# A change to a kernel

A Trainium2 kernel in Tile for eight cores. Each change is traced through the code before it is run; then its result is given, and at the end why.

## The inputs

From the reference program:

~~~python
D_MODEL = 2048
BATCH = 1
SEQ = 256
DEPTH = 2
N_MIXERS = 3
N_CONV_LAYERS = len(range(0, DEPTH, N_MIXERS))
N_GLA_LAYERS = len(range(1, DEPTH, N_MIXERS))
N_RET_LAYERS = len(range(2, DEPTH, N_MIXERS))
NORM_EPS = 1e-6
D_FF = -(-8 * D_MODEL // (3 * 256)) * 256
CONV_WIDTH = 3
GLA_HEADS = 4
GLA_KEY_DIM = D_MODEL // 2
GLA_DK = GLA_KEY_DIM // GLA_HEADS
GLA_DV = D_MODEL // GLA_HEADS
GLA_GATE_RANK = 16
GLA_GATE_TAU = 16.0
GLA_CHUNK = 64
GLA_IN_WIDTH = 2 * GLA_KEY_DIM + 2 * D_MODEL + GLA_GATE_RANK
RET_HEADS = 8
RET_DK = D_MODEL // RET_HEADS
RET_VALUE_FACTOR = 2
RET_V_WIDTH = RET_VALUE_FACTOR * D_MODEL
RET_DV = RET_V_WIDTH // RET_HEADS
RET_CHUNK = 128
RET_IN_WIDTH = 2 * D_MODEL + 2 * RET_V_WIDTH
ROPE_BASE = 10000.0
kernel_name = "hybrid_conv_gla_retention_trunk"
_drawn_inputs = setup_float32
def setup_float32(seed: int = 0) -> dict:
    key = jax.random.key(0)
    ks = jax.random.split(key, 17)
    f32 = jnp.float32
    nrm = lambda k, shape, scale: jax.random.normal(k, shape, f32) * scale
    D = D_MODEL
    return {
        "x": nrm(ks[0], (BATCH, SEQ, D), 1.0),
        "norm_mix": 1.0 + nrm(ks[1], (DEPTH, D), 0.02),
        "norm_ffn": 1.0 + nrm(ks[2], (DEPTH, D), 0.02),
        "norm_final": 1.0 + nrm(ks[3], (D,), 0.02),
        "conv_w_in": nrm(ks[4], (N_CONV_LAYERS, D, 3 * D), D ** -0.5),
        "conv_w": nrm(ks[5], (N_CONV_LAYERS, CONV_WIDTH, D), CONV_WIDTH ** -0.5),
        "conv_w_out": nrm(ks[6], (N_CONV_LAYERS, D, D), D ** -0.5),
        "gla_w_in": nrm(ks[7], (N_GLA_LAYERS, D, GLA_IN_WIDTH), D ** -0.5),
        "gla_w_gate2": nrm(ks[8], (N_GLA_LAYERS, GLA_GATE_RANK, GLA_KEY_DIM), GLA_GATE_RANK ** -0.5),
        "gla_b_gate": nrm(ks[9], (N_GLA_LAYERS, GLA_KEY_DIM), 0.1),
        "gla_norm": 1.0 + nrm(ks[10], (N_GLA_LAYERS, GLA_DV), 0.02),
        "gla_w_out": nrm(ks[11], (N_GLA_LAYERS, D, D), D ** -0.5),
        "ret_w_in": nrm(ks[12], (N_RET_LAYERS, D, RET_IN_WIDTH), D ** -0.5),
        "ret_w_out": nrm(ks[13], (N_RET_LAYERS, RET_V_WIDTH, D), RET_V_WIDTH ** -0.5),
        "ffn_w_in": nrm(ks[14], (DEPTH, D, 2 * D_FF), D ** -0.5),
        "ffn_w_out": nrm(ks[15], (DEPTH, D_FF, D), D_FF ** -0.5),
    }
def setup_float32(seed=0):
    import zlib
    import numpy as np
    out = dict(_drawn_inputs(seed))
    spreads = {}
    factors = {'norm_ffn': 3.257, 'norm_final': 2.943, 'gla_b_gate': 3.414, 'gla_norm': 7.026}
    for name, (base, spread) in spreads.items():
        noise = np.random.default_rng([zlib.crc32(name.encode()), seed]).standard_normal(out[name].shape)
        drawn = base * np.exp(spread * noise) if base else spread * noise
        out[name] = __import__('jax').numpy.asarray(drawn.astype(out[name].dtype))
    for name, factor in factors.items():
        out[name] = (out[name] * factor).astype(out[name].dtype)
    return out
def setup_inputs():
    return {k: jnp.asarray(v).astype(jnp.bfloat16) for k, v in setup_float32(0).items()}
~~~

## The kernel

This version passes the check below.

~~~python
import concourse.bass as bass
from concourse import mybir
from concourse.masks import make_identity
BF = mybir.dt.bfloat16
F32 = mybir.dt.float32
U8 = mybir.dt.uint8
A = mybir.AluOpType
ACT = mybir.ActivationFunctionType
AX = mybir.AxisListType
G = [list(range(8))]
EPS = 1e-6
DI = mybir.DependencyInfo
WARM0 = 24
D0, D1 = 4, 6
W1, W2, W3, W7, W8, W9, W10 = 0, 24, 10, 0, 0, 0, 44
ALL = ("core_a", "core_b", "hbm")
HEAD = ("core_a", "core_b")
def input_shard_spec():
    return {
        "norm_ffn": (None, ALL),
        "norm_final": (ALL,),
        "conv_w": (None, None, ALL),
        "conv_w_out": (None, None, ALL),
        "gla_w_gate2": (None, None, HEAD),
        "gla_b_gate": (None, HEAD),
        "gla_norm": (None, "hbm"),
        "gla_w_out": (None, None, ALL),
        "ffn_w_out": (None, ALL, None),
    }
def kernel(tc, ins, outs):
    nc = tc.nc
    out = outs[0]
    V, S, P, T = nc.vector, nc.scalar, nc.gpsimd, nc.tensor
    pid = nc.sync.partition_id()
    head = pid // 2
    vhead = nc.vector.partition_id() // 2
    with (
        tc.sbuf_pool(name="const", bufs=1) as cp,
        tc.sbuf_pool(name="wts", bufs=1) as wp,
        tc.sbuf_pool(name="ovl", bufs=1) as op,
        tc.sbuf_pool(name="act", bufs=2) as ap,
        tc.psum_pool(name="ps", bufs=4) as pp,
        tc.psum_pool(name="px", bufs=3) as px,
        tc.psum_pool(name="pw", bufs=1) as pw,
        tc.manual_schedule(engines={mybir.EngineType.PE, mybir.EngineType.DVE, mybir.EngineType.Activation}),
    ):
        def mm_tile():
            return pp.tile([128, 512], F32, name="mm")
        def ax_tile(dt=F32):
            return px.tile([128, 512 if dt == F32 else 1024], dt, name="ax")
        wq = []
        depth = [8]
        def wload(out, in_):
            i = nc.sync.dma_start(out=out, in_=in_)
            d = depth[0]
            if len(wq) >= d:
                tc.add_manual_dep(i.ins, wq[-d].ins.name, DI(mybir.DependencyClass.Sync, mybir.DependencyReason.DATA), reason="bounded prefetch")
            wq.append(i)
        x_ap = ins["x"][0]
        xin = [ap.tile([128, 2048], BF, name=f"xin{h}", tag="big", bufs=4) for h in range(2)]
        nc.sync.dma_start(out=xin[0][:], in_=x_ap[0:128, :])
        vecs = cp.tile([64, 128], BF, name="vecs")
        V.memset(vecs[:], 0.0)
        warm_b = cp.tile([128, 128], BF, name="warm_b")
        V.memset(warm_b[:], 0.0)
        ident = cp.tile([128, 128], BF, name="ident")
        make_identity(nc, ident[:])
        vrow = lambda a, n: vecs[a:a + n, :]
        S.dma_start(out=vrow(0, 16), in_=ins["norm_mix"][0].rearrange("(k p) -> k p", p=128))
        S.dma_start(out=vrow(18, 4), in_=ins["norm_ffn"].rearrange("l (k p) -> (l k) p", p=128))
        S.dma_start(out=vrow(22, 6), in_=ins["conv_w"][0].rearrange("w (k p) -> (w k) p", p=128))
        warm_ps = pw.tile([128, 512], F32, name="warm_ps")
        def warm(n):
            for _ in range(n):
                T.matmul(warm_ps[:, 0:128], warm_b[:], warm_b[:], start=True, stop=True)
        cw = ins["conv_w_in"][0].rearrange("(k p) (g n) -> p k g n", p=128, g=3)
        CK = [2, 2, 2, 2, 2, 2, 2, 2]
        wci = []
        k0 = 0
        for i, n in enumerate(CK):
            t = op.tile([128, n, 3, 256], BF, name=f"wci{i}", offset=k0 * 1536)
            for j in range(n):
                wload(t[:, j], cw[:, k0 + j, :, bass.ds(pid * 256, 256)])
                wci.append(t[:, j])
            k0 += n
            if i == 1:
                wload(xin[1][:], x_ap[128:256, :])
        vecs2 = cp.tile([64, 128], BF, name="vecs2")
        V.memset(vecs2[:], 0.0)
        xo = cp.tile([128, 2, 256], BF, name="xo")
        wload(xo[:], x_ap[:, bass.ds(pid * 256, 256)].rearrange("(h p) c -> p h c", p=128))
        wco = op.tile([128, 16, 256], BF, name="wco", offset=24576)
        wsrc = ins["conv_w_out"][0].rearrange("(k p) n -> p k n", p=128)
        for q in range(4):
            wload(wco[:, q * 4:q * 4 + 4, :], wsrc[:, q * 4:q * 4 + 4, :])
        def load_ffn_in(l):
            w = ins["ffn_w_in"][l].rearrange("(k p) n -> p k n", p=128)
            res = []
            for b, (c0, n, kk) in enumerate(((0, 256, 4 >> l), (256, 448, 2 >> l))):
                t = wp.tile([128, 16, 2 * n], BF, name=f"wfi{b}")
                for q in range(16 // kk):
                    for g in range(2):
                        wload(t[:, q * kk:(q + 1) * kk, g * n:(g + 1) * n], w[:, q * kk:(q + 1) * kk, bass.ds(pid * 704 + 5632 * g + c0, n)])
                res.append(t)
            return res
        def load_ffn_out(l):
            wo = wp.tile([128, 5, 2048], BF, name="wfo")
            src = ins["ffn_w_out"][l]
            n = 1024 >> l
            for k in range(5):
                for q in range(2048 // n):
                    wload(wo[:, k, q * n:(q + 1) * n], src[k * 128:k * 128 + 128, q * n:(q + 1) * n])
            w5 = wp.tile([128, 2048], BF, name="wfo5")
            if l == 0:
                V.memset(w5[64:128, :], 0.0)
            else:
                wload(w5[64:128, :], src[640:704, :])
            wload(w5[0:64, :], src[640:704, :])
            return [wo[:, k, :] for k in range(5)] + [w5[:]]
        depth[0] = D0
        wfi_0 = load_ffn_in(0)
        nc.sync.dma_start(out=vecs2[0:2, :], in_=ins["norm_mix"][1, bass.ds(pid * 256, 256)].rearrange("(k p) -> k p", p=128))
        nc.sync.dma_start(out=vecs2[4:6, :], in_=ins["gla_norm"][0].rearrange("(k p) -> k p", p=128))
        gfin = cp.tile([128, 256], BF, name="gfin")
        nc.sync.dma_start(out=gfin[:], in_=ins["norm_final"][:].partition_broadcast(128))
        wg2 = wp.tile([128, 256], BF, name="wg2")
        V.memset(wg2[:], 0.0)
        nc.sync.dma_start(out=wg2[0:16, :], in_=ins["gla_w_gate2"][0])
        nc.sync.dma_start(out=wg2[16:17, :], in_=ins["gla_b_gate"][0:1, :])
        wfo_0 = load_ffn_out(0)
        gw = ins["gla_w_in"][0].rearrange("(k p) n -> p k n", p=128)
        wvz = op.tile([128, 16, 272], BF, name="wvz", offset=8192)
        depth[0] = D1
        wload(wvz[:, :, 256:272], gw[:, :, 6144:6160])
        for q in range(8):
            ks = slice(q * 2, q * 2 + 2)
            wload(wvz[:, ks, 0:256], gw[:, ks, bass.ds(pid * 256 + 2048, 256)])
        wqk = op.tile([128, 16, 256], BF, name="wqk", offset=0)
        gqk = gw[:, :, 0:2048].rearrange("p k (g a c) -> p k g a c", g=2, a=4)
        for q in range(8):
            ks = slice(q * 2, q * 2 + 2)
            wload(wqk[:, ks, :], gqk[:, ks, bass.ds(pid % 2, 1), bass.ds(head, 1), :])
        wr = op.tile([128, 16, 256], BF, name="wr", offset=16896)
        for q in range(8):
            ks = slice(q * 2, q * 2 + 2)
            wload(wr[:, ks, :], gw[:, ks, bass.ds(pid * 256 + 4096, 256)])
        wgo = op.tile([128, 16, 256], BF, name="wgo", offset=25088)
        wsrc2 = ins["gla_w_out"][0].rearrange("(k p) n -> p k n", p=128)
        for q in range(8):
            ks = slice(q * 2, q * 2 + 2)
            wload(wgo[:, ks, :], wsrc2[:, ks, :])
        depth[0] = D1
        wfi_1 = load_ffn_in(1)
        wfo_1 = load_ffn_out(1)
        ones_f = cp.tile([128, 128], F32, name="ones_f")
        V.memset(ones_f[:], 1.0)
        ones_b = cp.tile([128, 128], BF, name="ones_b")
        V.memset(ones_b[:], 1.0)
        eps = cp.tile([128, 1], F32, name="eps")
        V.memset(eps[:], EPS)
        S.preload_act_table_set("natural_log_exp_and_others")
        ident_f = cp.tile([128, 128], F32, name="ident_f")
        sel = cp.tile([128, 4, 128], F32, name="sel")
        mk = cp.tile([128, 128], F32, name="mk")
        mask = cp.tile([128, 128], U8, name="mask")
        ssq8s = [cp.tile([128, 128], F32, name=f"ssq8_{i}") for i in range(8)]
        attsb = [cp.tile([128, 128], BF, name=f"att{h}") for h in range(2)]
        k0sb = [cp.tile([128, 2, 128], BF, name=f"k0{h}") for h in range(2)]
        zsb = [cp.tile([128, 128], BF, name=f"z{h}") for h in range(2)]
        hid = [cp.tile([128, 6, 128], BF, name=f"hid{h}") for h in range(2)]
        ubuf = cp.tile([128, 2, 258], F32, name="ubuf")
        P.memset(ubuf[:, :, 0:2], 0.0)
        for t in ssq8s + attsb + k0sb:
            P.memset(t[:], 0.0)
        for t in hid:
            P.memset(t[:, 5, :], 0.0)
        P.memset(sel[:], 1.0)
        P.affine_select(out=sel[:], in_=sel[:], compare_op=A.is_ge, fill=0.0, base=0,
                        pattern=[[-2, 4], [0, 128]], channel_multiplier=1)
        P.affine_select(out=sel[:], in_=sel[:], compare_op=A.is_ge, fill=0.0, base=1,
                        pattern=[[2, 4], [0, 128]], channel_multiplier=-1)
        P.affine_select(out=mk[:], in_=ones_f[:], compare_op=A.is_ge, fill=0.0, base=0,
                        pattern=[[1, 128]], channel_multiplier=-1)
        for t in zsb:
            P.memset(t[:], 1.0)
        ssq_i = [0]
        warm(WARM0)
        vps = ax_tile(BF)
        T.transpose(vps[:, 0:64], vecs[:], ident[0:64, 0:64])
        vec = cp.tile([128, 64], F32, name="vec")
        V.tensor_copy(vec[:], vps[:, 0:64])
        vc = lambda i: vec[:, i:i + 1]
        hT0 = [ap.tile([128, 16, 128], BF, name=f"hT0{h}", tag="big", bufs=4) for h in range(2)]
        def x_transpose(h):
            for q in range(4):
                ps = ax_tile(BF)
                for j in range(4):
                    T.transpose(ps[:, j * 128:(j + 1) * 128], xin[h][:, (q * 4 + j) * 128:(q * 4 + j + 1) * 128], ident[:])
                if q == 2 or (q == 0 and h == 1):
                    for j in range(4):
                        k = q * 4 + j
                        S.activation(hT0[h][:, k, :], ps[:, j * 128:(j + 1) * 128], ACT.Copy, scale=vc(k))
                else:
                    V.tensor_tensor(hT0[h][:, q * 4:q * 4 + 4, :], ps[:, 0:512].rearrange("p (k s) -> p k s", k=4),
                                    vec[:, q * 4:q * 4 + 4].unsqueeze(2).broadcast_to([128, 4, 128]), op=A.mult)
        R = cp.tile([128, 2, 128], F32, name="R")
        R2 = cp.tile([128, 2, 128], F32, name="R2")
        ssx = [ap.tile([128, 1], F32, name="ssx") for h in range(2)]
        xdg = [ap.tile([128, 128], F32, name="dg", tag="f512", bufs=4) for h in range(2)]
        def x_sq(h):
            junk = ap.tile([128, 2048], BF, name="junk", tag="a2a", bufs=2)
            S.activation(junk[:], xin[h][:], ACT.Square, accum_out=ssx[h][:])
            V.tensor_scalar(xdg[h][:], ident[:], ssx[h][:], None, op0=A.mult)
        def x_norm(h):
            ps = ax_tile()
            T.matmul(ps[:, 0:128], ones_f[:], xdg[h][:], start=True, stop=True)
            ln = ap.tile([128, 129], F32, name="ln", bufs=2)
            S.activation(ln[:, 0:128], ps[:, 0:128], ACT.Ln, bias=eps[:], scale=1.0 / 2048)
            S.activation(R[:, h, :], ln[:, 0:128], ACT.Exp, scale=-0.5)
            S.activation(R2[:, h, :], ln[:, 0:128], ACT.Exp, scale=-1.0)
        def gather(h, mine, recv, kind="m"):
            with tc.collective(replica_groups=G, shared_outs=[recv], sems=1, stream=f"{kind}{h}") as cc:
                i = cc.remote_dma_broadcast_einops(recv, mine, remote_sem=cc.sems[0], repeat="R p f -> S p R f")
                cc.wait_inc(cc.sems[0], i, acquire=[recv])
        def pub_main(h, xn, gi, vv):
            mine = ap.tile([128, 2, 128], BF, name="mine", bufs=4)
            for j in range(2):
                V.tensor_scalar(mine[:, j, :], xn[:, j, :], vv(gi + j), None, op0=A.mult)
            recv = ap.tile([128, 8, 256], BF, name="recv", tag="recv", bufs=4)
            gather(h, mine[:].rearrange("p j s -> p (j s)"), recv[:])
            sq = ap.tile([128, 2, 128], BF, name="sq", bufs=4)
            S.activation(sq[:], xn[:], ACT.Square)
            return recv, sq
        def ssq_pe(sq):
            ps = ax_tile()
            for j in range(2):
                T.matmul(ps[:, 0:128], ones_b[:], sq[:, j, :], start=(j == 0), stop=(j == 1))
            t = ap.tile([1, 128], F32, name="ssqr", bufs=4)
            V.tensor_copy(t[:], ps[0:1, 0:128])
            return t
        def pub_ssq(h, sq):
            t = ssq_pe(sq)
            s8 = ssq8s[ssq_i[0]]
            ssq_i[0] += 1
            with tc.collective(replica_groups=G, shared_outs=[s8[0:8, :]], sems=1, stream=f"q{h}") as cc:
                i = cc.remote_dma_broadcast_einops(s8[0:8, :], t[:], remote_sem=cc.sems[0], repeat="R p f -> S (R p) f")
                cc.wait_inc(cc.sems[0], i, acquire=[s8[0:8, :]])
            return s8
        def rnorm(s8):
            ps = ax_tile()
            T.matmul(ps[:, 0:128], ones_f[:], s8[:], start=True, stop=True)
            T.matmul(ps[:, 128:129], s8[:], ones_f[:, 0:1], start=True, stop=True)
            ln = ap.tile([128, 129], F32, name="ln", bufs=2)
            S.activation(ln[:], ps[:, 0:129], ACT.Ln, bias=eps[:], scale=1.0 / 2048)
            rs = ap.tile([128, 129], F32, name="rs", bufs=4)
            S.activation(rs[:], ln[:], ACT.Exp, scale=-0.5)
            return rs
        def kview(recv):
            return recv[:].rearrange("p r (j s) -> p (r j) s", j=2)
        def bc(rs, n, p=128):
            return rs[0:p, 0:128].unsqueeze(1).broadcast_to([p, n, 128])
        cps = [[mm_tile(), mm_tile()] for h in range(2)]
        def conv_k(h, k):
            for m in range(6):
                ps = cps[h][0] if m < 4 else cps[h][1]
                c = (m % 4) * 128
                T.matmul(ps[:, c:c + 128], wci[k][:, m // 2, (m % 2) * 128:(m % 2) * 128 + 128], hT0[h][:, k, :],
                         start=(k == 0 and m in (0, 4)), stop=(k == 15), skip_group_check=True)
        def conv_mid(h):
            bcp, uu = cps[h]
            s0 = h * 128
            cr = ap.tile([128, 2, 128], F32, name="cr", tag="f1k", bufs=9)
            V.tensor_tensor(cr[:], bcp[:, 256:512].rearrange("p (j s) -> p j s", j=2), R2[:, h:h + 1, :].broadcast_to([128, 2, 128]), op=A.mult)
            V.tensor_tensor(ubuf[:, :, 2 + s0:2 + s0 + 128], cr[:], uu[:, 0:256].rearrange("p (j s) -> p j s", j=2), op=A.mult)
            br = ap.tile([128, 2, 128], F32, name="br", tag="f1k", bufs=9)
            V.tensor_tensor(br[:], bcp[:, 0:256].rearrange("p (j s) -> p j s", j=2), R[:, h:h + 1, :].broadcast_to([128, 2, 128]), op=A.mult)
            mine = ap.tile([128, 2, 128], BF, name="mine", bufs=4)
            for j in range(2):
                t = ap.tile([128, 128], F32, name=f"ct{j}", tag="f512", bufs=4)
                S.activation(t[:], ubuf[:, j, s0:s0 + 128], ACT.Copy, scale=vc(22 + j))
                V.scalar_tensor_tensor(t[:], ubuf[:, j, s0 + 1:s0 + 129], vc(24 + j), t[:], op0=A.mult, op1=A.add)
                V.scalar_tensor_tensor(t[:], ubuf[:, j, s0 + 2:s0 + 130], vc(26 + j), t[:], op0=A.mult, op1=A.add)
                V.tensor_tensor(mine[:, j, :], t[:], br[:, j, :], op=A.mult)
            recv = ap.tile([128, 8, 256], BF, name="recv", tag="recv", bufs=4)
            gather(h, mine[:].rearrange("p j s -> p (j s)"), recv[:])
            return recv
        def proj_out(hidT, w):
            ps = mm_tile()
            for m in range(2):
                for k in range(16):
                    T.matmul(ps[:, m * 128:(m + 1) * 128], w[:, k, m * 128:(m + 1) * 128], hidT[:, k, :], start=(k == 0), stop=(k == 15))
            return ps[:, 0:256].rearrange("p (j s) -> p j s", j=2)
        def add_res(ps, res):
            xn = ap.tile([128, 2, 128], F32, name="xn", bufs=5)
            V.tensor_tensor(xn[:], ps, res, op=A.add)
            return xn
        def sigmoid(dst, g):
            S.activation(dst, g, ACT.Exp, scale=-1.0)
            S.activation(dst, dst, ACT.Ln, bias=1.0)
            S.activation(dst, dst, ACT.Exp, scale=-1.0)
        def ffn_mm(hT, wi, chunks):
            ps = mm_tile()
            for m, (b, c) in enumerate(chunks):
                for k in range(16):
                    T.matmul(ps[:, m * 128:(m + 1) * 128], wi[b][:, k, c:c + 128], hT[:, k, :], start=(k == 0), stop=(k == 15))
            return ps
        CH = [[(0, c) for c in (0, 128, 256, 384)],
              [(1, c) for c in (0, 128, 256, 384)],
              [(1, c) for c in (512, 640, 768)]]
        def ffn_act(h, b, ps, rs, hid, st):
            p4 = lambda a, z: ps[a:z, :].rearrange("p (m s) -> p m s", m=4)
            if b < 2:
                n = 2 + 2 * b
                gu = ap.tile([128, 4, 128], F32, name="gu", tag="f2k", bufs=3)
                sg = ap.tile([128, n, 128], F32, name=f"sg{b}", tag="f2k", bufs=3)
                V.tensor_tensor(gu[:], p4(0, 128), bc(rs, 4), op=A.mult)
                sigmoid(sg[:], gu[:, 0:n, :])
            if b == 0:
                V.tensor_tensor(gu[:, 2:4, :], gu[:, 0:2, :], gu[:, 2:4, :], op=A.mult)
                V.tensor_tensor(hid[:, 0:2, :], sg[:], gu[:, 2:4, :], op=A.mult)
            elif b == 1:
                gs = ap.tile([128, 4, 128], F32, name="gs", tag="u4", bufs=2)
                V.tensor_tensor(gs[:], gu[:], sg[:], op=A.mult)
                V.tensor_tensor(hid[0:64, 2, :], gs[0:64, 0, :], gu[64:128, 3, :], op=A.mult)
                V.tensor_tensor(gs[:], gs[:], bc(rs, 4), op=A.mult)
                st["gs"] = gs
            else:
                gs = st["gs"]
                V.tensor_tensor(hid[64:128, 2:5, :], gs[64:128, 0:3, :], p4(0, 64)[:, 0:3, :], op=A.mult)
                V.tensor_tensor(hid[0:64, 3:6, :], gs[0:64, 1:4, :], p4(64, 128)[:, 0:3, :], op=A.mult)
        def alltoall(h, y):
            recv = ap.tile([128, 8, 256], BF, name="a2a", tag="a2a", bufs=2)
            with tc.collective(replica_groups=G, shared_outs=[recv[:]], sems=1, stream=f"r{h}") as cc:
                i = cc.remote_dma_broadcast_einops(recv[:], y, remote_sem=cc.sems[0], rearrange="R p S f -> S p R f")
                cc.wait_inc(cc.sems[0], i, acquire=[recv[:]])
            return recv
        def core_sum(recv):
            ps = ax_tile()
            for r in range(8):
                T.matmul(ps[:, 0:256], ident[:], recv[:, r, :], start=(r == 0), stop=(r == 7))
            return ps
        def ffn_out(h, hid, wo, natural, hook=lambda b: None, lead=0):
            y = ap.tile([128, 2048], BF, name="y", tag="big", bufs=4)
            bank = {}
            def mms(b, ks):
                if b not in bank:
                    bank[b] = mm_tile()
                ps = bank[b]
                if natural:
                    for k in ks:
                        T.matmul(ps[:], hid[:, k, :], wo[k][:, b * 512:(b + 1) * 512], start=(k == 0), stop=(k == 5))
                else:
                    for m in range(4):
                        d = (b * 4 + m) * 128
                        for k in ks:
                            T.matmul(ps[:, m * 128:(m + 1) * 128], wo[k][:, d:d + 128], hid[:, k, :],
                                     start=(k == 0 and m == 0), stop=(k == 5), skip_group_check=True)
            for b in range(lead):
                mms(b, (0, 1))
            for b in range(4):
                mms(b, range(2 if b < lead else 0, 6))
                ps = bank[b]
                if b == 3:
                    S.activation(y[:, 1536:1792], ps[:, 0:256], ACT.Copy)
                    V.tensor_copy(y[:, 1792:2048], ps[:, 256:512])
                elif b % 2 == 0:
                    S.activation(y[:, b * 512:(b + 1) * 512], ps[:], ACT.Copy)
                else:
                    V.tensor_copy(y[:, b * 512:(b + 1) * 512], ps[:])
                hook(b)
            return alltoall(h, y[:].rearrange("p (r f) -> p r f", r=8))
        x_transpose(0)
        for k in range(4):
            conv_k(0, k)
        x_transpose(1)
        for k in range(4, 16):
            conv_k(0, k)
            if k % 4 == 3:
                conv_k(1, k // 4 - 1)
            if k == 4:
                x_sq(0)
                x_sq(1)
            if k == 11:
                x_norm(0)
            if k == 13:
                x_norm(1)
        rA = conv_mid(0)
        for k in range(3, 16):
            conv_k(1, k)
        V.tensor_copy(mask[:], mk[:])
        rB = conv_mid(1)
        xps = ax_tile(BF)
        for h in range(2):
            for j in range(2):
                T.transpose(xps[:, (j * 2 + h) * 128:(j * 2 + h + 1) * 128], xo[:, h, j * 128:(j + 1) * 128], ident[:])
        xres = ap.tile([128, 2, 256], F32, name="xres", tag="rs4", bufs=1)
        V.tensor_copy(xres[:], xps[:, 0:512].rearrange("p (j s) -> p j s", j=2))
        V.tensor_copy(ident_f[:], ident[:])
        warm(W1)
        x1, pub1, sq1 = [], [], []
        for h, r in ((0, rA), (1, rB)):
            ps = proj_out(kview(r), wco)
            xn = add_res(ps, xres[:, :, h * 128:(h + 1) * 128])
            x1.append(xn)
            rc, sq = pub_main(h, xn, 18, vc)
            pub1.append(rc)
            sq1.append(sq)
            warm(W2 if h == 0 else W3)
        s81 = [pub_ssq(0, sq1[0])]
        rs1 = [None, None]
        st0 = [{}, {}]
        def ffn0_in(b, h):
            ps = ffn_mm(kview(pub1[h]), wfi_0, CH[b])
            if b == 0:
                if h == 0:
                    s81.append(pub_ssq(1, sq1[1]))
                rs1[h] = rnorm(s81[h])
            ffn_act(h, b, ps, rs1[h], hid[h], st0[h])
        for b, h in ((0, 0), (0, 1), (1, 0), (2, 0), (1, 1)):
            ffn0_in(b, h)
        vps2 = ax_tile(BF)
        T.transpose(vps2[:, 0:64], vecs2[:], ident[0:64, 0:64])
        vec2 = cp.tile([128, 64], F32, name="vec2")
        V.tensor_copy(vec2[:], vps2[:, 0:64])
        vc2 = lambda i: vec2[:, i:i + 1]
        x2, pub2, sq2 = [None, None], [None, None], [None, None]
        def finish_ffn0(h, recv):
            ps = core_sum(recv)
            x2[h] = add_res(ps[:, 0:256].rearrange("p (j s) -> p j s", j=2), x1[h][:])
            pub2[h], sq2[h] = pub_main(h, x2[h], 0, vc2)
        recvA = ffn_out(0, hid[0], wfo_0, False)
        ffn0_in(2, 1)
        st8 = {}
        def mid0(b):
            if b == 0:
                finish_ffn0(0, recvA)
            if b == 2:
                st8["s8a"] = pub_ssq(0, sq2[0])
        recvB = ffn_out(1, hid[1], wfo_0, False, mid0, 2)
        def gla_z(h, hT, s8):
            zp = ax_tile()
            for k in range(16):
                T.matmul(zp[0:16, 0:128], wvz[:, k, 256:272], hT[:, k, :], start=(k == 0), stop=(k == 15))
            rs = rnorm(s8)
            V.tensor_tensor(zsb[h][0:16, :], zp[0:16, 0:128], rs[0:16, 0:128], op=A.mult)
            return dict(rs=rs)
        def gla_qk_mm(h, hT, d):
            qk = mm_tile()
            for m in range(2):
                for k in range(16):
                    T.matmul(qk[:, m * 128:(m + 1) * 128], wqk[:, k, m * 128:m * 128 + 128], hT[:, k, :], start=(k == 0), stop=(k == 15))
                if m == 0:
                    gla_gate1(h, d)
                    if h == 1:
                        gla_state2(dA)
            mine = ap.tile([128, 256], BF, name="mine", bufs=4)
            V.tensor_copy(mine[:], qk[:, 0:256])
            rqk = ap.tile([128, 8, 256], BF, name="rqk", tag="big", bufs=4)
            gather(h, mine[:], rqk[:], "k")
            d["rqk"] = rqk
            gla_gate2a(h, d)
        def gla_v(h, hT, d):
            vz = mm_tile()
            for k in range(16):
                T.matmul(vz[:, 0:256], hT[:, k, :], wvz[:, k, 0:256], start=(k == 0), stop=(k == 15))
            v = ap.tile([128, 256], BF, name="v")
            S.activation(v[:], vz[:, 0:256], ACT.Copy, scale=d["rs"][:, 128:129])
            d["v"] = v
        def gla_gate1(h, d):
            gp = ax_tile()
            for j in range(2):
                T.matmul(gp[:, j * 128:(j + 1) * 128], wg2[:, j * 128:(j + 1) * 128], zsb[h][:], start=True, stop=True)
            au = ap.tile([128, 2, 128], F32, name="gau", tag="f1k", bufs=9)
            gv = gp[:, 0:256].rearrange("p (j s) -> p j s", j=2)
            S.activation(au[:], gv, ACT.Abs)
            S.activation(au[:], au[:], ACT.Exp, scale=-1.0)
            S.activation(au[:], au[:], ACT.Ln, bias=1.0)
            d.update(gv=gv, au=au)
        def gla_gate2a(h, d):
            g = ap.tile([128, 2, 128], F32, name="gg", tag="f1k", bufs=9)
            V.scalar_tensor_tensor(g[:], d["gv"], 0.0, d["au"][:], op0=A.min, op1=A.subtract)
            cum = ap.tile([128, 2, 2, 64], F32, name="cum", tag="f1k", bufs=9)
            for j in range(2):
                for c in range(2):
                    V.tensor_tensor_scan(cum[:, j, c, :], ones_f[:, 0:64], g[:, j, c * 64:c * 64 + 64], 0.0, op0=A.mult, op1=A.add)
            eq = ap.tile([128, 2, 2, 64], F32, name="eq", tag="f1k", bufs=9)
            S.activation(eq[:], cum[:], ACT.Exp, scale=1.0 / 16)
            ek = ap.tile([128, 2, 3, 64], F32, name="ek", bufs=1)
            S.activation(ek[:, :, 0:3:2, :], cum[:], ACT.Exp, scale=-1.0 / 16)
            d.update(ek=ek, eq=eq)
        def gla_gate2b(h, d):
            ek, eq, rs = d["ek"], d["eq"], d["rs"]
            rv = rs[:, 0:128].rearrange("p (c s) -> p c s", c=2).unsqueeze(1).broadcast_to([128, 2, 2, 64])
            V.tensor_tensor(ek[:, :, 0:3:2, :], ek[:, :, 0:3:2, :], rv, op=A.mult)
            V.tensor_tensor(ek[:, :, 1, :], ek[:, :, 0, :], eq[:, :, 0, 63:64].broadcast_to([128, 2, 64]), op=A.mult)
            er = ap.tile([128, 2, 2, 64], F32, name="er", tag="f1k", bufs=9)
            V.scalar_tensor_tensor(er[:], eq[:], 1.0 / 16, rv, op0=A.mult, op1=A.mult)
            d["er"] = er
        def gla_gate3(h, d):
            e = ap.tile([128, 2, 2, 64], F32, name="est", tag="f1k", bufs=9)
            if h == 0:
                V.tensor_tensor(e[:], d["ek"][:, :, 1:3, :], d["eq"][:, :, 1, 63:64].unsqueeze(2).broadcast_to([128, 2, 2, 64]), op=A.mult)
            else:
                V.tensor_copy(e[:, :, 0, :], d["er"][:, :, 0, :])
                V.tensor_tensor(e[:, :, 1, :], d["er"][:, :, 1, :], d["eq"][:, :, 0, 63:64].broadcast_to([128, 2, 64]), op=A.mult)
            d["est"] = e
        def gla_qk(h, d):
            ek, er, rqk = d["ek"], d["er"], d["rqk"]
            qk = [rqk[:, bass.ds(vhead * 2 + m, 1), :].rearrange("p o (j s) -> p (o j) s", j=2) for m in range(2)]
            f = lambda t: t.rearrange("p j c s -> p j (c s)")
            qx = ap.tile([128, 2, 128], BF, name="qx")
            V.tensor_tensor(qx[:], qk[0], f(er[:]), op=A.mult)
            V.tensor_tensor(k0sb[h][:, :, 0:64], qk[1][:, :, 0:64], ek[:, :, 0, :], op=A.mult)
            ke = ap.tile([128, 2, 128], BF, name="ke")
            V.tensor_tensor(ke[:], qk[1], f(ek[:, :, 1:3, :]), op=A.mult)
            d.update(qx=qx, ke=ke, q=qk[0], k=qk[1])
        def gla_qs(h, d):
            xs = ap.tile([128, 2, 128], BF, name=f"xs{h}", tag="xs", bufs=1)
            V.tensor_tensor(xs[:], d["k" if h == 0 else "q"], d["est"][:].rearrange("p j c s -> p j (c s)"), op=A.mult)
            d["xs"] = xs
        def gla_r_mm(h, hT, d, m):
            if m == 0:
                d["rps"] = mm_tile()
            rps = d["rps"]
            for k in range(16):
                T.matmul(rps[:, m * 128:(m + 1) * 128], wr[:, k, m * 128:(m + 1) * 128], hT[:, k, :], start=(k == 0), stop=(k == 15))
        def gla_r(h, d):
            rps = d["rps"]
            r = ap.tile([128, 2, 128], F32, name="r", tag="f1k", bufs=9)
            V.tensor_tensor(r[:], rps[:, 0:256].rearrange("p (m s) -> p m s", m=2), bc(d["rs"], 2), op=A.mult)
            sg = ap.tile([128, 2, 128], F32, name="sg", tag="f1k", bufs=9)
            sigmoid(sg[:], r[:])
            d.update(r=r, sg=sg)
        def gla_sr(d):
            r, sg = d["r"], d["sg"]
            sr = ap.tile([128, 2, 128], F32, name="sr", tag="f1k", bufs=9)
            for j in range(2):
                V.scalar_tensor_tensor(sr[:, j, :], r[:, j, :], vc2(4 + j), sg[:, j, :], op0=A.mult, op1=A.mult)
            d["sr"] = sr
        def gla_att(h, d):
            at = ax_tile()
            for j in range(2):
                T.matmul(at[:, 0:64], k0sb[h][:, j, :], d["qx"][:, j, 0:64], start=(j == 0), stop=(j == 1))
            for j in range(2):
                T.matmul(at[:, 64:128], d["ke"][:, j, :], d["qx"][:, j, 64:128], start=(j == 0), stop=(j == 1))
            V.copy_predicated(attsb[h][:], mask[:], at[:, 0:128])
        def gla_state(d):
            kp = d["xs"]
            kt = ax_tile(BF)
            for t in range(2):
                T.transpose(kt[:, t * 128:(t + 1) * 128], kp[:, t, :], ident[:])
            kpT = ap.tile([128, 2, 128], BF, name="kpT", bufs=1)
            S.activation(kpT[:].rearrange("p t s -> p (t s)"), kt[:, 0:256], ACT.Copy)
            d["kpT"] = kpT
        def gla_state2(d):
            kpT = d["kpT"]
            sp = ax_tile()
            for t in range(2):
                T.matmul(sp[:, t * 256:(t + 1) * 256], kpT[:, t, :], d["v"][:], start=True, stop=True)
            st = cp.tile([128, 2, 256], BF, name="st")
            S.activation(st[:].rearrange("p t s -> p (t s)"), sp[:], ACT.Copy)
            st8["S"] = st
        def gla_o(h, d):
            ops = mm_tile()
            for j in range(2):
                o = ops[:, j * 128:(j + 1) * 128]
                if h == 1:
                    for t in range(2):
                        T.matmul(o, st8["S"][:, t, j * 128:(j + 1) * 128], d["xs"][:, t, :], start=(t == 0), stop=False)
                T.matmul(o, d["v"][:, j * 128:(j + 1) * 128], attsb[h][:], start=(h == 0), stop=True)
            ov = ops[:, 0:256].rearrange("p (j s) -> p j s", j=2)
            sq = ap.tile([128, 2, 128], BF, name="sq", bufs=4)
            S.activation(sq[:], ov, ACT.Square)
            mine = ap.tile([128, 2, 128], BF, name="mine", bufs=4)
            V.tensor_tensor(mine[:], ov, d["sr"][:], op=A.mult)
            recv = ap.tile([128, 8, 256], BF, name="recv", tag="recv", bufs=4)
            gather(h, mine[:].rearrange("p j s -> p (j s)"), recv[:])
            return recv, sq
        def gla_out(recv, m):
            hv = kview(recv)
            ps = mm_tile()
            for hd in range(4):
                for k in range(4 * hd, 4 * hd + 4):
                    T.matmul(ps[:, hd * 128:(hd + 1) * 128], wgo[:, k, m * 128:(m + 1) * 128], hv[:, k, :], start=(k % 4 == 0), stop=(k % 4 == 3))
            return ps
        def head_norm(s8):
            ps = ax_tile()
            for hd in range(4):
                T.matmul(ps[:, hd * 128:(hd + 1) * 128], sel[:, hd, :], s8[:], start=True, stop=True)
            ln = ap.tile([128, 512], F32, name="ln4", tag="f2k", bufs=3)
            S.activation(ln[:], ps[:], ACT.Ln, bias=eps[:], scale=1.0 / 512)
            rs = ap.tile([128, 512], F32, name="rs4", tag="rs4", bufs=1)
            S.activation(rs[:], ln[:], ACT.Exp, scale=-0.5)
            return rs
        x3, pub3, sq3 = [], [], []
        def gla_back(h, recv, s4):
            rs = head_norm(s4)
            xn = ap.tile([128, 2, 128], F32, name="xn", bufs=5)
            mine = ap.tile([128, 2, 128], BF, name="mine", bufs=4)
            for m in range(2):
                bank = gla_out(recv, m)
                t = ap.tile([128, 4, 128], F32, name="t4", tag="f2k", bufs=3)
                t2 = ap.tile([128, 2, 128], F32, name="t2", tag="f1k", bufs=9)
                V.tensor_tensor(t[:], bank[:].rearrange("p (h s) -> p h s", h=4), rs[:].rearrange("p (h s) -> p h s", h=4), op=A.mult)
                V.tensor_tensor(t2[:], t[:, 0:2, :], t[:, 2:4, :], op=A.add)
                V.tensor_tensor(t2[:, 0, :], t2[:, 0, :], t2[:, 1, :], op=A.add)
                V.tensor_tensor(xn[:, m, :], t2[:, 0, :], x2[h][:, m, :], op=A.add)
                V.tensor_scalar(mine[:, m, :], xn[:, m, :], vc(20 + m), None, op0=A.mult)
            rc = ap.tile([128, 8, 256], BF, name="recv", tag="recv", bufs=4)
            gather(h, mine[:].rearrange("p j s -> p (j s)"), rc[:])
            sq = ap.tile([128, 2, 128], BF, name="sq", bufs=4)
            S.activation(sq[:], xn[:], ACT.Square)
            x3.append(xn)
            pub3.append(rc)
            sq3.append(sq)
        hA = kview(pub2[0])
        dA = gla_z(0, hA, st8["s8a"])
        gla_qk_mm(0, hA, dA)
        gla_r_mm(0, hA, dA, 0)
        finish_ffn0(1, recvB)
        gla_gate2b(0, dA)
        gla_r_mm(0, hA, dA, 1)
        gla_r(0, dA)
        gla_v(0, hA, dA)
        s8b = pub_ssq(1, sq2[1])
        gla_qk(0, dA)
        warm(W7)
        gla_att(0, dA)
        gla_sr(dA)
        recA, sqA = gla_o(0, dA)
        warm(W8)
        s4a = pub_ssq(0, sqA)
        gla_gate3(0, dA)
        gla_qs(0, dA)
        hB = kview(pub2[1])
        dB = gla_z(1, hB, s8b)
        gla_state(dA)
        gla_qk_mm(1, hB, dB)
        gla_back(0, recA, s4a)
        gla_gate2b(1, dB)
        gla_gate3(1, dB)
        gla_r_mm(1, hB, dB, 0)
        gla_r_mm(1, hB, dB, 1)
        gla_r(1, dB)
        s8c = [pub_ssq(0, sq3[0])]
        gla_v(1, hB, dB)
        gla_qk(1, dB)
        gla_qs(1, dB)
        warm(W9)
        gla_att(1, dB)
        gla_sr(dB)
        recB, sqB = gla_o(1, dB)
        st1 = [{}, {}]
        rs3 = [None, None]
        def ffn1_in(b, h):
            ps = ffn_mm(kview(pub3[h]), wfi_1, CH[b])
            if b == 0:
                rs3[h] = rnorm(s8c[h])
            ffn_act(h, b, ps, rs3[h], hid[h], st1[h])
        ffn1_in(0, 0)
        s4b = pub_ssq(1, sqB)
        ffn1_in(1, 0)
        ffn1_in(2, 0)
        gla_back(1, recB, s4b)
        def finish_ffn1(h, parts):
            red = ax_tile()
            for j in range(2):
                T.matmul(red[:, j * 128:(j + 1) * 128], x3[h][:, j, :], ident_f[:], start=(j == 0), stop=False, skip_group_check=True)
            if h == 1:
                warm(W10)
            for r in range(8):
                T.matmul(red[:, 0:256], ident[:], parts[:, r, :], start=False, stop=(r == 7), skip_group_check=True)
            junk = ap.tile([128, 256], F32, name="jf", tag="f1k", bufs=9)
            ssc = ap.tile([128, 1], F32, name="ssc")
            S.activation(junk[:], red[:, 0:256], ACT.Square, accum_out=ssc[:])
            mine = ap.tile([128, 256], BF, name="mine", bufs=4)
            V.tensor_tensor(mine[:], red[:, 0:256], gfin[:], op=A.mult)
            recv = ap.tile([128, 8, 256], BF, name="recv", tag="recv", bufs=4)
            gather(h, mine[:], recv[:])
            sc8 = ap.tile([128, 8], F32, name="sc8")
            with tc.collective(replica_groups=G, shared_outs=[sc8[:]], sems=1, stream=f"q{h}") as cc:
                i = cc.remote_dma_broadcast_einops(sc8[:], ssc[:], remote_sem=cc.sems[0], repeat="R p f -> S p (R f)")
                cc.wait_inc(cc.sems[0], i, acquire=[sc8[:]])
            return recv, sc8
        def finish_norm(h, recv, sc8):
            ss = ap.tile([128, 1], F32, name="ss")
            V.tensor_reduce(ss[:], sc8[:], axis=AX.X, op=A.add)
            lnf = ap.tile([128, 1], F32, name="lnf")
            S.activation(lnf[:], ss[:], ACT.Ln, bias=eps[:], scale=1.0 / 2048)
            rf = ap.tile([128, 1], F32, name="rf")
            S.activation(rf[:], lnf[:], ACT.Exp, scale=-0.5)
            of = ap.tile([128, 2048], BF, name="of", tag="big", bufs=4)
            rv = recv[:].rearrange("p r c -> p (r c)")
            orow = out[0, h * 128:(h + 1) * 128, :]
            for q, c in enumerate((slice(0, 1408), slice(1408, 2048))):
                if q == 0:
                    V.tensor_scalar(of[:, c], rv[:, c], rf[:], None, op0=A.mult)
                else:
                    S.activation(of[:, c], rv[:, c], ACT.Copy, scale=rf[:])
                (nc.sync if q == 0 else S).dma_start(out=orow[:, c], in_=of[:, c])
        partsA = ffn_out(0, hid[0], wfo_1, True, lambda b: s8c.append(pub_ssq(1, sq3[1])) if b == 1 else None)
        for b in range(3):
            ffn1_in(b, 1)
        done = [finish_ffn1(0, partsA)]
        partsB = ffn_out(1, hid[1], wfo_1, True, lead=2)
        finish_norm(0, *done[0])
        finish_norm(1, *finish_ffn1(1, partsB))
~~~

## The check

Each version is built for the chip and then run in the instruction-level simulator with its race detector on. The run must end, and the outputs must be finite and agree with the reference within bounds. A version can fail by a data race, a semaphore race, a deadlock, NaN or inf, wrong values, a read of memory that it has not written, or a refusal by the build. The simulator fills memory that was never written with NaN and refuses most reads of bytes that still belong to an earlier tile. Tile gives a tile its slot at its first write; tiles of one tag take their slots in the order in which the code first writes them, while other ready work may be reordered; a deadlock over slots is found when the kernel is built. The race detector takes semaphore waits and drains, with what follows from them, as order. Queue order serves between TensorE's matmuls and transposes, except in the row-tile case below; on another engine it does not order a compute instruction's write after an earlier compute instruction's read, whatever the distance. It also counts as data races, when nothing orders them, two engines on one PSUM bank and 32-partition quadrant, reads included; two matmuls from different row tiles of one tiling mode into one bank and quadrant; and two Pool instructions in which different Q7 cores both read or both write the same 16 partitions, the cores being counted from each operand's start partition. A wait on an engine's compute instruction covers its earlier compute instructions. Most reads of SBUF or PSUM bytes last written under another tensor's name are refused, padding included.

## Change 1, to the kernel above

~~~diff
--- before.py
+++ after.py
@@ -12,7 +12,7 @@
 DI = mybir.DependencyInfo
 WARM0 = 24
 D0, D1 = 4, 6
-W1, W2, W3, W7, W8, W9, W10 = 0, 24, 10, 0, 0, 0, 44
+W1, W2, W3, W7, W8, W9, W10 = 0, 24, 10, 12, 12, 10, 44
 ALL = ("core_a", "core_b", "hbm")
 HEAD = ("core_a", "core_b")
 def input_shard_spec():
@@ -103,6 +103,8 @@
                         wload(t[:, q * kk:(q + 1) * kk, g * n:(g + 1) * n], w[:, q * kk:(q + 1) * kk, bass.ds(pid * 704 + 5632 * g + c0, n)])
                 res.append(t)
             return res
+        w5 = cp.tile([128, 2048], BF, name="wfo5")
+        V.memset(w5[64:128, :], 0.0)
         def load_ffn_out(l):
             wo = wp.tile([128, 5, 2048], BF, name="wfo")
             src = ins["ffn_w_out"][l]
@@ -110,11 +112,6 @@
             for k in range(5):
                 for q in range(2048 // n):
                     wload(wo[:, k, q * n:(q + 1) * n], src[k * 128:k * 128 + 128, q * n:(q + 1) * n])
-            w5 = wp.tile([128, 2048], BF, name="wfo5")
-            if l == 0:
-                V.memset(w5[64:128, :], 0.0)
-            else:
-                wload(w5[64:128, :], src[640:704, :])
             wload(w5[0:64, :], src[640:704, :])
             return [wo[:, k, :] for k in range(5)] + [w5[:]]
         depth[0] = D0
@@ -437,28 +434,23 @@
             if b == 2:
                 st8["s8a"] = pub_ssq(0, sq2[0])
         recvB = ffn_out(1, hid[1], wfo_0, False, mid0, 2)
-        def gla_z(h, hT, s8):
+        def gla_z(h, hT, d, s8):
             zp = ax_tile()
             for k in range(16):
                 T.matmul(zp[0:16, 0:128], wvz[:, k, 256:272], hT[:, k, :], start=(k == 0), stop=(k == 15))
             rs = rnorm(s8)
             V.tensor_tensor(zsb[h][0:16, :], zp[0:16, 0:128], rs[0:16, 0:128], op=A.mult)
-            return dict(rs=rs)
-        def gla_qk_mm(h, hT, d):
+            d["rs"] = rs
+        def gla_qk_mm(h, hT):
             qk = mm_tile()
             for m in range(2):
                 for k in range(16):
                     T.matmul(qk[:, m * 128:(m + 1) * 128], wqk[:, k, m * 128:m * 128 + 128], hT[:, k, :], start=(k == 0), stop=(k == 15))
-                if m == 0:
-                    gla_gate1(h, d)
-                    if h == 1:
-                        gla_state2(dA)
             mine = ap.tile([128, 256], BF, name="mine", bufs=4)
             V.tensor_copy(mine[:], qk[:, 0:256])
             rqk = ap.tile([128, 8, 256], BF, name="rqk", tag="big", bufs=4)
             gather(h, mine[:], rqk[:], "k")
-            d["rqk"] = rqk
-            gla_gate2a(h, d)
+            return dict(rqk=rqk)
         def gla_v(h, hT, d):
             vz = mm_tile()
             for k in range(16):
@@ -597,15 +589,14 @@
             rs = head_norm(s4)
             xn = ap.tile([128, 2, 128], F32, name="xn", bufs=5)
             mine = ap.tile([128, 2, 128], BF, name="mine", bufs=4)
+            t = ap.tile([128, 2, 4, 128], F32, name="t4", tag="a2a", bufs=2)
             for m in range(2):
                 bank = gla_out(recv, m)
-                t = ap.tile([128, 4, 128], F32, name="t4", tag="f2k", bufs=3)
-                t2 = ap.tile([128, 2, 128], F32, name="t2", tag="f1k", bufs=9)
-                V.tensor_tensor(t[:], bank[:].rearrange("p (h s) -> p h s", h=4), rs[:].rearrange("p (h s) -> p h s", h=4), op=A.mult)
-                V.tensor_tensor(t2[:], t[:, 0:2, :], t[:, 2:4, :], op=A.add)
-                V.tensor_tensor(t2[:, 0, :], t2[:, 0, :], t2[:, 1, :], op=A.add)
-                V.tensor_tensor(xn[:, m, :], t2[:, 0, :], x2[h][:, m, :], op=A.add)
-                V.tensor_scalar(mine[:, m, :], xn[:, m, :], vc(20 + m), None, op0=A.mult)
+                V.tensor_tensor(t[:, m], bank[:].rearrange("p (h s) -> p h s", h=4), rs[:].rearrange("p (h s) -> p h s", h=4), op=A.mult)
+            V.tensor_tensor(t[:, :, 0:2, :], t[:, :, 0:2, :], t[:, :, 2:4, :], op=A.add)
+            V.tensor_tensor(t[:, :, 0, :], t[:, :, 0, :], t[:, :, 1, :], op=A.add)
+            V.tensor_tensor(xn[:], t[:, :, 0, :], x2[h][:], op=A.add)
+            V.tensor_tensor(mine[:], xn[:], vec[:, 20:22].unsqueeze(2).broadcast_to([128, 2, 128]), op=A.mult)
             rc = ap.tile([128, 8, 256], BF, name="recv", tag="recv", bufs=4)
             gather(h, mine[:].rearrange("p j s -> p (j s)"), rc[:])
             sq = ap.tile([128, 2, 128], BF, name="sq", bufs=4)
@@ -614,9 +605,11 @@
             pub3.append(rc)
             sq3.append(sq)
         hA = kview(pub2[0])
-        dA = gla_z(0, hA, st8["s8a"])
-        gla_qk_mm(0, hA, dA)
+        dA = gla_qk_mm(0, hA)
+        gla_z(0, hA, dA, st8["s8a"])
         gla_r_mm(0, hA, dA, 0)
+        gla_gate1(0, dA)
+        gla_gate2a(0, dA)
         finish_ffn0(1, recvB)
         gla_gate2b(0, dA)
         gla_r_mm(0, hA, dA, 1)
@@ -633,17 +626,20 @@
         gla_gate3(0, dA)
         gla_qs(0, dA)
         hB = kview(pub2[1])
-        dB = gla_z(1, hB, s8b)
+        dB = gla_qk_mm(1, hB)
+        gla_z(1, hB, dB, s8b)
         gla_state(dA)
-        gla_qk_mm(1, hB, dB)
+        gla_r_mm(1, hB, dB, 0)
+        gla_gate1(1, dB)
+        gla_state2(dA)
+        gla_gate2a(1, dB)
         gla_back(0, recA, s4a)
         gla_gate2b(1, dB)
         gla_gate3(1, dB)
-        gla_r_mm(1, hB, dB, 0)
         gla_r_mm(1, hB, dB, 1)
         gla_r(1, dB)
+        gla_v(1, hB, dB)
         s8c = [pub_ssq(0, sq3[0])]
-        gla_v(1, hB, dB)
         gla_qk(1, dB)
         gla_qs(1, dB)
         warm(W9)
~~~

### Trace

1. The hunks, in order.
 a. `W7, W8, W9` go from 0 to 12, 12, 10: more matmuls into `warm_ps`, pool `pw`.
 b. `w5` becomes one tile in `cp`, named `wfo5`, made once before `load_ffn_out`; its upper half is memset once.
 c. Inside `load_ffn_out` the per-layer `wp` tile, the memset and the layer-1 upper load go; `wload(w5[0:64, :], ...)` stays.
 d. `gla_z` takes `d` and stores `rs`; `gla_qk_mm` loses its gate and state calls and returns `dict(rqk=rqk)`.
 e. `gla_back` uses one `t` of [128, 2, 4, 128] F32 in tag `a2a`; the tags `f2k` and `f1k` lose a user, and the adds are batched.
 f. The call order in both GLA halves changes; `gla_v` of half 1 moves ahead of `pub_ssq(0, sq3[0])`.

2. Hunk a. `warm(n)` writes `warm_ps[:, 0:128]` with `start=True, stop=True`. Only TensorE touches that one-bank tile, and `warm_b` was memset at the top. The operands are full 128-row tiles, so no second row tile appears. Nothing reads `warm_ps`; the hunk costs time only.

3. Hunks b and c, data. The old body made a fresh `wfo5` tile on each call, with one slot in `wp`; the second one could be written only after the first was released. Now both calls write the same tile object. In code order:
 - `V.memset(w5[64:128, :], 0.0)`
 - `wfo_0 = load_ffn_out(0)`: writes `w5[0:64]` with `src[640:704]` of layer 0
 - `wfo_1 = load_ffn_out(1)`: writes `w5[0:64]` with layer 1
 - much later, `ffn_out(0, hid[0], wfo_0, False)` reads `wo[5] = w5[:]`.
 Is the upper half covered? Yes: the memset clears rows 64 to 127, `hid[h][:, 5, :]` was zeroed, and the only write of `ffn_act` that reaches chunk 5 is `hid[0:64, 3:6, :]`, so rows 64 to 127 of chunk 5 multiply zero by zero.

4. Which write does the layer-0 read see? Dependences follow the traced order. The last write to `w5[0:64]` traced before any `ffn_out` matmul is layer 1's load, because `load_ffn_out(1)` is called in the setup part. So each `k = 5` matmul of layer 0 has a read-after-write dependence on the layer-1 load. By value alone, 64 of this core's 704 hidden rows would meet layer-1 weights, a finite error. Whether that point is reached depends on when the layer-1 load can issue.

5. When can the layer-1 `w5` load issue? `wload` adds a Sync dependence on `wq[-d]`, with `d = depth[0] = D1 = 6`. In `load_ffn_out(1)`, `n = 1024 >> 1 = 512`, so `wo` takes 5 * 4 = 20 loads, and the `w5` load follows them. `wq[-6]` is then the 15th of these, `k = 3, q = 2` (counting from k = 0), a write into the second `wfo` tile. Its completion is required first.

6. When can that `wo` load issue? `wo = wp.tile([128, 5, 2048], BF, name="wfo")` is in `wp` with `bufs=1`. The second `wfo` tile gets the slot only after the first `wfo` is released, and release depends on all accessors of the first: the matmuls with k = 0 to 4 in `ffn_out(0, hid[0], wfo_0, ...)` and in `ffn_out(1, hid[1], wfo_0, ...)`.

7. Can those matmuls all run? PE is under `manual_schedule`, so its order is the code's. In `ffn_out(0, ..., False)` with `lead=0`, the first trip is b = 0, m = 0, k = 0..5. At k = 5 the matmul reads `w5[:]` and waits for the layer-1 load (step 4). The next, m = 1, k = 0, reads `wfo_0` again and stands behind it. Middle trip b = 2 and last trip b = 3, and all of the second half, stand behind it too. So:
 - matmul b = 0, m = 0, k = 5 waits for the layer-1 `w5` load;
 - that load waits for `wq[-6]`, a write to the second `wfo` tile;
 - that write waits for release of the first `wfo` tile;
 - that release waits for matmuls placed after the k = 5 one on PE.
 The ring is closed on every schedule.

8. Could a reordering on the sync engine break it? Other ready work may be reordered there, but the `w5` load is not ready: the manual dependence holds it behind `wq[-6]`. The bounded prefetch chain is explicit, and slot release is tied to accessors, so no schedule escapes. Previously the k = 5 matmul read a separate first tile whose load had no tie to layer 1.

9. Hunk d. `gla_gate1` reads `zsb[h]`, written by `gla_z`, and `gla_z` now precedes it in both halves. `d["rs"]` is set before `gla_gate2b`, `gla_r` and `gla_v`. `gla_state2(dA)` follows `gla_state(dA)` and has `dA["v"]`. In half 1, `gp` is live with the `sp` tile: two of the three `px` slots, and `gla_gate2a` follows, releasing `gp` before `gla_back` needs `head_norm`.

10. Hunk e. `t` is 2 * 4 * 128 * 4 = 4096 bytes, and a `[128, 8, 256]` BF tile is 8 * 256 * 2 = 4096, so the `a2a` slot size is unchanged. Its predecessors `recvA` and `recvB` are consumed by `core_sum` before either `gla_back`. The in-place adds are exact-index overlaps (output `t[:, :, 0:2]` on the same elements as input 0), and each step depends on the previous one. `vec[:, 20:22]` broadcast matches `vc(20 + m)`. Each VectorE call has at most one PSUM tensor input.

11. Hunk f. In half 1, `rps` from `gla_r_mm(1, hB, dB, 0)` stays open across the two banks of `gla_back(0)`: three of four `pp` slots. Moving `gla_v` before `pub_ssq` needs `hB`, `dB["rs"]` and `wvz`. This closes.

12. Weighing. The changes in the GLA part hold. The merged `w5` tile has the layer-1 load ahead of the layer-0 reads in the dependence order, while that load hangs on a `wfo` slot that only those blocked matmuls free. The wrong weights of step 4 would be second, since they need the loop to get through. A slot cycle is found when the kernel is built, so the forecast is a deadlock, certain on every schedule.

Verdict before the run: it deadlocks (chance of passing: 2 in 100).

### Result

The version deadlocked.

~~~text
concourse.bass_interp.DeadlockException: Deadlock detected!
Tile wfi1_273 (needed by I-274, InstDMACopy from kernel.py::54) is waiting for a slot of tag 'wfi1' (without tag= or offset=, a tile's tag is its name) of pool 'wts' (bufs=1); all of that tag's slots are held by wfi1_182.
If the tiles on a line above must be live at the same time, raise bufs= for their tag or give some of them another tag.
Core 0, ins I-275, InstDMACopy from kernel.py::54 deadlocked waiting for instruction I-274, InstDMACopy from kernel.py::54 to start in instruction I-275
Core 0, ins I-276, InstDMACopy from kernel.py::54 deadlocked waiting for instruction I-275, InstDMACopy from kernel.py::54 to start in instruction I-276
Core 0, ins I-282, InstDMACopy from kernel.py::54 deadlocked waiting for instruction I-276, InstDMACopy from kernels/kernel.p
~~~

## Trying a fix

Steps 4 and 7 found it: `ffn_out(0, ...)` waits at k = 5 for the layer-1 `w5` load. The printed edge comes earlier than step 6's: `wfi1_273`, whose load is `I-274`, needs `wfi1_182`, still owed to `ffn0_in(2, 1)` behind that matmul. The message is cut after `I-282`.

~~~diff
--- before.py
+++ after.py
@@ -113,5 +113,6 @@
                 for q in range(2048 // n):
                     wload(wo[:, k, q * n:(q + 1) * n], src[k * 128:k * 128 + 128, q * n:(q + 1) * n])
-            wload(w5[0:64, :], src[640:704, :])
+            if l == 0:
+                wload(w5[0:64, :], src[640:704, :])
             return [wo[:, k, :] for k in range(5)] + [w5[:]]
         depth[0] = D0
@@ -435,4 +436,5 @@
                 st8["s8a"] = pub_ssq(0, sq2[0])
         recvB = ffn_out(1, hid[1], wfo_0, False, mid0, 2)
+        wload(w5[0:64, :], ins["ffn_w_out"][1][640:704, :])
         def gla_z(h, hT, d, s8):
             zp = ax_tile()
~~~

The layer-1 load now follows both layer-0 readers of `w5` in the code, so they see layer 0 and the load waits for them; both layer-1 calls follow it. The single tile and single memset stay, and no space is added: a second 4096-byte tile might not fit. `wq[-6]` is still a `wo` load, whose slot those readers free. The remaining risk is a fault in the reordered GLA part that the build stop hid; its tile counts appear sound. Chance of passing: 88 in 100.

The patched version passed the check.

The run confirms that deferring only layer 1's `w5` load clears the ring and gives values within bounds; the patched version was not run on a chip. The patch cures the fault and keeps the single tile and memset. It gives up only having that load inside `load_ffn_out`. A separate layer-1 `w5` tile could also serve, if `cp` has 4096 more bytes per partition. No run tested the other hunks alone.

## Why change 1 failed

Tile takes dependences from traced order and frees a slot only after all accessors of its tile. The layer-1 `w5` load, for which the layer-0 `k = 5` matmul waits, is tied back to the loads of `wfi1_273` through the waits on `wq[-6]`, six loads at a time.

Before the change, each call made `w5` afresh in `wp`, so layer 0 read its own tile and its `k = 5` matmul had no tie to layer 1's loads.

On a chip. The build stops while the instructions are being ordered, so no program exists and nothing reaches a chip.

The trace in hindsight. The root is right: steps 3 and 4 found the shared `w5` and the reversed dependence. The ring was drawn through a later slot than the one in the message. Steps 5 to 7 leave out `load_ffn_in(1)`, whose loads precede those of `load_ffn_out(1)`. The `wfo` hold they describe follows from the code but is not the slot in the message.

The second fault, step 4's wrong weights, is absent from the patched version, where the layer-1 load is traced after layer 0's reads. That pass also bears out the conclusions of steps 9 to 11 for the simulator, though no run took those hunks one by one.

To carry over. When two per-layer tiles are merged into one, check that each layer's load is traced after the previous layer's last read, and follow the prefetch chain behind the early load to every single-slot tag it passes, in order.
